# A change to a kernel

A Trainium2 kernel in raw Bass. Each change is traced through the code before it is run; then its result is given, and at the end why.

## The inputs

From the reference program:

~~~python
D_MODEL = 1024
BATCH = 1
SEQ = 256
DEPTH = 2
SSD_EXPAND = 2
SSD_D_INNER = SSD_EXPAND * D_MODEL
SSD_HEAD_DIM = 64
SSD_HEADS = SSD_D_INNER // SSD_HEAD_DIM
SSD_GROUPS = 4
SSD_HEADS_PER_GROUP = SSD_HEADS // SSD_GROUPS
SSD_STATE = 128
SSD_CONV = 4
SSD_CHUNK = 128
SSD_CONV_CH = SSD_D_INNER + 2 * SSD_GROUPS * SSD_STATE
ATTN_HEADS = 16
ATTN_KV_HEADS = 2
ATTN_HEAD_DIM = 64
ATTN_WIDTH = ATTN_HEADS * ATTN_HEAD_DIM
Q_BLOCK = 128
TOPK_MAX = 256
IDX_HEADS = 8
IDX_DIM = 64
ROPE_THETA = 10000.0
MEM_LEN = 256
XATTN_HEADS = 4
XATTN_HEAD_DIM = D_MODEL // XATTN_HEADS
MOE_GROUPS = 4
MOE_EXPERTS_PER_GROUP = 8
MOE_EXPERTS = MOE_GROUPS * MOE_EXPERTS_PER_GROUP
MOE_D_FF = 256
MOE_TOPK_IN_GROUP = 2
RMS_EPS = 1e-6
IN_WIDTHS = (SSD_D_INNER, SSD_CONV_CH, SSD_HEADS, ATTN_WIDTH, ATTN_KV_HEADS * ATTN_HEAD_DIM,
             ATTN_KV_HEADS * ATTN_HEAD_DIM, IDX_HEADS * IDX_DIM, IDX_DIM, IDX_HEADS, D_MODEL, D_MODEL)
D_IN_PROJ = sum(IN_WIDTHS)
def setup_inputs(seed: int = 0) -> dict:
    key = jax.random.key(seed)
    ks = iter(jax.random.split(key, 40))
    def nrm(shape, scale):
        return jax.random.normal(next(ks), shape, F32) * scale
    def gain(shape):
        return 1.0 + nrm(shape, 0.02)
    D, L_ = D_MODEL, DEPTH
    dt0 = jnp.exp(jax.random.uniform(next(ks), (L_, SSD_HEADS), F32)
                  * (np.log(0.1) - np.log(1e-3)).astype(np.float32) + np.float32(np.log(1e-3)))
    dt_bias = dt0 + jnp.log(-jnp.expm1(-dt0))
    a_log = jnp.log(jax.random.uniform(next(ks), (L_, SSD_HEADS), F32, 1.0, 16.0))
    return {
        'x': nrm((BATCH, SEQ, D), 1.0),
        'mem': nrm((BATCH, MEM_LEN, D), 1.0),
        'norm_mix': gain((L_, D)),
        'w_in': nrm((L_, D, D_IN_PROJ), D ** -0.5),
        'conv_w': nrm((L_, SSD_CONV, SSD_CONV_CH), 0.5),
        'conv_b': nrm((L_, SSD_CONV_CH), 0.02),
        'dt_bias': dt_bias,
        'a_log': a_log,
        'd_skip': gain((L_, SSD_HEADS)),
        'ssd_norm': gain((L_, SSD_D_INNER)),
        'w_ssd_o': nrm((L_, SSD_D_INNER, D), SSD_D_INNER ** -0.5),
        'w_attn_o': nrm((L_, ATTN_WIDTH, D), ATTN_WIDTH ** -0.5),
        'w_out': nrm((L_, D, D), D ** -0.5),
        'norm_xattn': gain((L_, D)),
        'norm_mem': gain((L_, D)),
        'w_cq': nrm((L_, D, D), D ** -0.5),
        'w_ckv': nrm((L_, D, 2 * D), D ** -0.5),
        'w_co': nrm((L_, D, D), D ** -0.5),
        'norm_ffn': gain((L_, D)),
        'w_group': nrm((L_, D, MOE_GROUPS), D ** -0.5),
        'b_group': nrm((L_, MOE_GROUPS), 0.01),
        'w_router': nrm((L_, D, MOE_EXPERTS), D ** -0.5),
        'b_router': nrm((L_, MOE_EXPERTS), 0.01),
        'w_gate_e': nrm((L_, MOE_GROUPS, MOE_EXPERTS_PER_GROUP, D, MOE_D_FF), D ** -0.5),
        'w_up_e': nrm((L_, MOE_GROUPS, MOE_EXPERTS_PER_GROUP, D, MOE_D_FF), D ** -0.5),
        'w_down_e': nrm((L_, MOE_GROUPS, MOE_EXPERTS_PER_GROUP, MOE_D_FF, D), MOE_D_FF ** -0.5),
        'norm_final': gain((D,)),
    }
def setup_inputs(seed=0):
    import zlib
    import numpy as np
    out = dict(_drawn_inputs(seed))
    spreads = {}
    factors = {'norm_xattn': 3.751,
     'norm_mem': 3.71,
     'b_router': 2.798,
     'norm_final': 21.92,
     'b_group': 5.451,
     'norm_ffn': 3.015}
    for name, (base, spread) in spreads.items():
        noise = np.random.default_rng([zlib.crc32(name.encode()), seed]).standard_normal(out[name].shape)
        drawn = base * np.exp(spread * noise) if base else spread * noise
        out[name] = __import__('jax').numpy.asarray(drawn.astype(out[name].dtype))
    for name, factor in factors.items():
        out[name] = (out[name] * factor).astype(out[name].dtype)
    return out
~~~

## The kernel

This version passes the check below. Parts that the changes do not touch are left out, as marked.

~~~python
import math
from contextlib import ExitStack
import concourse.bass as bass
from concourse import mybir
F32 = mybir.dt.float32
I32 = mybir.dt.int32
ALU = mybir.AluOpType
ACT = mybir.ActivationFunctionType
AX_X = mybir.AxisListType.X
P = 128
NEG = -1.0e30
TAKEN = -3.0e38
# ... lines 13 to 15 left out
KC = D // P
# ... lines 17 to 20 left out
CC = CH // P
# ... lines 22 to 26 left out
G, E, F = 4, 8, 256
# ... lines 28 to 41 left out
P_CW, P_CB, P_NM, P_NX, P_NE, P_NF, P_SN, P_DTB, P_AL, P_DS, P_BR, P_NFR = (
# ... lines 43 to 56 left out
def make_order():
# ... lines 58 to 98 left out
    o += [("norm", 1), ("ck", 0)] + [("hT", 1, i) for i in range(4)] + [("ck", 1), ("sums", "h")]
    o += [("cv", 0), ("cv", 1), ("cq", 0)]
    o += [("part", ("cq", 1), 0), ("join", ("cq", 1), 0), ("xscore", 0), ("xscore", 1)]
    o += [("part", ("cq", 1), 1), ("xsoft", 0), ("xsoft", 1), ("join", ("cq", 1), 1), ("xprobT", 0), ("xprobT", 1)]
# ... lines 103 to 112 stand in the diff
JOBS_OF = {
    "hT": (1, "both"), "small": (2, "dve"), "kv": (2, "dve"), "xbc": (2, "dve"),
    "acum": (1, "dve"), "kT": (1, "dve"), "kiT": (1, "dve"), "qiT": (1, "act"), "idx": (2, "act"),
    "xT": (1, "act"), "bT": (1, "act"), "cb": (1, "dve"), "qT": (1, "act"), "acumT": (1, "dve"),
    "score": (2, "dve"), "probT": (1, "act"), "pv": (1, "act"), "whole_gate": (2, "act"),
    "yT": (1, "act"), "memT": (1, "act"),
    "xscore": (1, "act"), "xprobT": (1, "act"), "xpv": (1, "dve"), "co": (2, "dve"),
    "hX": (1, "act"), "router": (1, "dve"), "rank": (1, "dve"), "count": (1, "dve"),
# ... lines 121 to 123 left out
SEVEN = {"qi": "h0", "q": "h0", "z": "h0", "gate": "h0", "ssdo": "y", "atto": "att", "wo": "merged", "ck": "mem", "cv": "mem", "cq": "h"}
# ... lines 125 to 127 left out
UNITS = [st[1] if st[0] == "part" else st for st in ORDER
         if st[0] in SEVEN or st[0] == "part" and st[1][0] in SEVEN and st[2] == 0]
# ... lines 130 to 133 left out
    for st in ORDER:
        if st[0] in SEVEN:
# ... lines 136 to 144 left out
        elif st[0] in JOBS_OF:
# ... lines 146 to 150 left out
JOBS = make_jobs()
JOB = {(st, i): k for k, (st, i, _) in enumerate(JOBS)}
OWNER = [own for _, _, own in JOBS]
RANK = [sum(o == OWNER[k] for o in OWNER[:k + 1]) for k in range(len(JOBS))]
DRAINS = {own: OWNER.count(own) for own in ("dve", "act")}
NJ = len(JOBS)
FIRST_GATHER = (4, 5, 6, 7)
# ... lines 158 to 163 left out
CHUNKS = [(st, i) for st in WHOLE if st[0] in CHUNKED for i in range(CHUNKED[st[0]])]
CHUNK = {c: k for k, c in enumerate(CHUNKS)}
W_SLOTS = 4
# ... lines 167 to 172 left out
NCH = len(CHUNKS)
SLOT = [(c - NCH) % W_SLOTS for c in range(NCH)]
NTH = [SLOT[:c].count(SLOT[c]) for c in range(NCH)]
S = 32
BE = 4
NB = E // BE
PARTS = 2
# ... lines 180 to 184 left out
def last_job(c):
    (st, i) = CHUNKS[c]
    if st[0] in SEVEN:
        return JOB[(st, PRODUCTS[-1])]
    return JOB[(st, 1 if JOBS_OF[st[0]][0] == 2 else 0)]
# ... lines 190 to 196 left out
        self.eng, self.sem, self.n = eng, sem, 0
# ... lines 198 to 201 left out
def trunk(nc, x, mem, w_in, w_ssd_o, w_attn_o, w_out, w_cq, w_ckv, w_co, w_group, w_router,
          w_gate, w_up, w_down, params, consts, gain_final, out):
    with ExitStack() as ctx:
        def sb(name, shape, dt=F32):
            return ctx.enter_context(nc.sbuf_tensor(name, shape, dt))
        def sem(name):
            return ctx.enter_context(nc.semaphore(name))
# ... lines 209 to 237 left out
        prm_ffn = sb("prm_ffn", [P, KC])
# ... lines 239 to 266 left out
        xg = cols(big, 0, KC, E * S)
        sel = cols(big, 2048, TT, E * S)
# ... lines 269 to 334 left out
        up_part = [wring[:, 2 * i:2 * i + 2, :, :].rearrange("p (w j) k n -> p w j (k n)", w=1).rearrange("p w j (h m) -> p w (j h) m", h=2)[:, 0]
                   for i in range(PARTS)]
        xn_eighth = xn[:, :, :].rearrange("p t (q c) -> p t c q", c=KC)
# ... lines 338 to 343 left out
        bank = [ctx.enter_context(nc.psum_tensor(f"bank{b}", [P, NCOL], F32)) for b in range(8)]
# ... lines 345 to 348 left out
        w_in_sem = [sem(f"chunk_in{s}") for s in range(W_SLOTS)]
        up_part_in = [sem(f"gate_up_in{i}") for i in range(PARTS)]
# ... lines 351 to 353 left out
        d_in_sem = [sem(f"down_in{i}") for i in range(2 * NB)]
# ... lines 355 to 391 left out
        rstd_rdy = sem("rstd_ready")
        ssq_rdy = sem("y_squares_ready")
        rt_in = sem("router_exponents_ready")
# ... lines 395 to 401 stand in the diff
        qi_rdy = sem("index_queries_roped")
        z_rdy = sem("z_silu_ready")
        g_rdy = sem("gate_sigmoid_ready")
# ... lines 405 to 411 stand in the diff
        sel_rdy = sem("selection_ready")
        gat_s = sem("gathered")
        xgv_rdy = sem("gathered_x_even_blocks")
        xga_rdy = sem("gathered_x_odd_blocks")
        st_rdy = sem("slot_weights_transposed")
        gu_s = sem("gate_up_part_used")
# ... lines 418 to 424 left out
        sct_s = sem("scattered")
        add_s = sem("h_added")
        fin_s = sem("final_of_tile_1_ready")
# ... lines 428 to 433 stand in the diff
            eng.wait_ge(drained_s[OWNER[job]], l * DRAINS[OWNER[job]] + RANK[job])
        def all_drained(eng, l, jobs):
            for own in ("dve", "act"):
                mine = [j for j in jobs if OWNER[j] == own]
                if mine:
                    drained(eng, l, max(mine))
        def landed(l, c):
            return (l * SLOT.count(SLOT[c]) + (NTH[c] + 1)) * 32
        def settle(eng):
            eng.nop(nofuse=True)
        def drain_inc(ins, job):
            ins.then_inc(drained_s[OWNER[job]], 1)
# ... lines 446 to 448 left out
        def passes(eng, engine, l):
            eng.wait_ge(keys_rdy, l + 1)
            settle(eng)
# ... lines 452 to 463 left out
        def _(sp):
# ... lines 465 to 467 left out
            sp.nop().then_inc(gu_s, PARTS)
            sp.nop().then_inc(dn_s, NB)
            sp.nop().then_inc(ds_s, 2 * NB)
            def rows(w, a, b):
                return w.rearrange("(c p) n -> p c n", p=P)[:, :, a:b]
            def chunk(l, c, before):
                st, part = CHUNKS[c]
                kind = st[0]
                if c < W_SLOTS:
                    sp.wait_ge(gu_s, before * (PARTS * NB) + (SLOT[c] // 2 + 1))
# ... lines 478 to 503 left out
            def save_acum(l):
                drained(sp, l, JOB[(("acumT",), 0)])
                settle(sp)
                sp.dma_start(acum_rows[l].rearrange("t h s -> h t s"), acum_turned).then_inc(ac_saved, 16)
            def acum_to_all(l, n):
                t, g = SSD[n]
                if n == 0:
                    sp.wait_ge(ac_saved, l * 16 + 16)
                    settle(sp)
# ... lines 513 to 517 left out
                settle(sp)
                row = acum_rows[l, t, g * HG:(g + 1) * HG, :].rearrange("h s -> (h s)")
                sp.dma_start(mm_[:, (n + 1) % 2, :], bc(row, 0, P)).then_inc(dec_in[n % 2], 16)
            def down(l, u, g, b, i):
                if i == 0:
                    sp.wait_ge(dn_s, u * NB + (b + 1))
                else:
                    sp.wait_ge(ds_s, u * (2 * NB) + (2 * b + 2))
# ... lines 526 to 531 stand in the diff
                        if opening and b == 0 and i == 1:
                            sp.wait_ge(gu_s, u * (PARTS * NB) + (i + 1))
                            settle(sp)
                            src = w_up[l, g, 0:BE].rearrange("j (p k) n -> p j (k n)", p=P)
                            for half, got in enumerate((up_half_in, up_part_in[i])):
                                filled(sp, l, last_job(NCH - PARTS + half))
                                settle(sp)
                                js = slice(half * (BE // 2), (half + 1) * (BE // 2))
                                sp.dma_start(up_part[i][:, js, :], src[:, js, :]).then_inc(got, 16)
                            down(l, u, g, 1, 0)
                            continue
                        if opening and b == 1 and i == 0:
                            src = w_gate[l, g, BE:2 * BE].rearrange("j (p k) n -> p j (k n)", p=P)
                            for half, got in enumerate((gate_half_in, up_part_in[i])):
                                if half == 0:
                                    sp.wait_ge(gate_half_used, l + 1)
                                else:
                                    sp.wait_ge(gu_s, u * (PARTS * NB) + (PARTS * b + i + 1))
                                settle(sp)
# ... lines 551 to 562 stand in the diff
            before = 0
            for l in range(DEPTH):
                sp.wait_ge(prm_used, l + 1)
                settle(sp)
                sp.dma_start(prm[:, :], params[l]).then_inc(prm_in, 16)
                z0 = CHUNK[(("z", 0), 0)]
                ahead_of = {z0 + 2: (0,), z0 + 4: (1, 2), z0 + 5: (3, 4), z0 + 6: (5, 6), z0 + 7: (7,)}
                for c in range(NCH):
                    if c == CHUNK[(("xbc", 4), 0)]:
# ... lines 572 to 574 left out
                    chunk(l, c, before)
                    if c == CHUNK[(("cq", 0), 0)]:
                        filled(sp, l, JOB[(("memT", 3), 0)])
                        settle(sp)
                        src = w_down[l, 1, 0:BE].rearrange("j (k p) n -> p k j n", p=P)
                        sp.dma_start(mix_rows, src[:, 0]).then_inc(mix_in, 16)
                        drained(sp, l, JOB[(GATES[3], 4)])
# ... lines 582 to 592 stand in the diff
                for i in range(1, PLAIN):
                    experts(l, before + i, i, down_ahead=[(0, 0)] if i == 1 else [])
                if l == DEPTH - 1:
                    sp.wait_ge(dn_s, (before + 2) * NB + 1)
                    settle(sp)
                    sp.dma_start(fgain, gain_final).then_inc(fin_in, 16)
                total, after = passes(sp, SP, l)
                with sp.Fori(PLAIN, total) as i:
                    experts(l, before + i, group_of(SP, i))
                before = after
# ... lines 603 to 607 left out
        def _(pool):
# ... lines 609 to 612 left out
            for l in range(DEPTH):
# ... lines 614 to 619 left out
                for n, (t, g) in enumerate(SSD):
                    if n == 0:
                        drained(pool, l, JOB[(("xT", 7), 0)])
# ... lines 623 to 638 left out
                drained(pool, l, JOB[(GATES[3], 4)])
# ... lines 640 to 652 left out
        def _(pe):
# ... lines 654 to 659 left out
            def free(l, job, also=()):
                all_drained(pe, l, list(also) + ([job - 8] if job >= 8 else []))
            def chunk_in(l, c):
                pe.wait_ge(w_in_sem[SLOT[c]], landed(l, c))
            def by_token(l, st, src, width=NCOL, blocks_by=None, tile_by=None, tiles=range(TT), ks=range(KC)):
                c = CHUNK[(st, 0)]
                chunk_in(l, c)
                for t in tiles:
# ... lines 668 to 672 left out
                    elif tile_by:
                        drained(pe, l, tile_by[t])
                    for i in ks:
                        k = (FIRST_BLOCK + i) % KC if blocks_by else i
                        if k in waits and i and k % 2 == 0:
                            drained(pe, l, waits[k])
# ... lines 679 to 682 left out
            def by_channel(l, st, src, made_by=None, after=None, tiles=range(2)):
                c = CHUNK[(st, 0)]
                chunk_in(l, c)
                for j in tiles:
# ... lines 687 to 689 left out
                    for i in range(2):
                        m = (2 * j + i) * P
                        for n in range(KC):
                            k = (2 * FIRST_PAIR + n) % KC
                            if made_by and m == 0 and n in (2, 4, 6):
                                drained(pe, l, JOB[((*made_by, k // 2), 0)])
# ... lines 696 to 731 left out
            def stage(l, st):
# ... lines 733 to 788 left out
                elif kind == "idx":
                    _, t, i = st
                    jobs = [JOB[(st, r)] for r in range(2)]
                    all_drained(pe, l, [JOB[(("kiT",), 0)], JOB[(("qiT", 1), 0)]] + [job - 8 for job in jobs])
# ... lines 793 to 826 left out
                elif kind == "ssd":
# ... lines 828 to 840 left out
                    if t == 0:
                        drained(pe, l, JOB[(("bT",), 0)])
                        ins = nc.tensor.matmul(bank[bank_of(job)][:, :], btok[:, g * SN:(g + 1) * SN], xdtt[:, :],
                                               start=True, stop=True)
                    else:
                        drained(pe, l, JOB[(("ssd", g), 1)])
# ... lines 847 to 849 left out
                elif kind == "score":
                    t, i = PAIRS[st[1]]
                    jobs = [JOB[(st, r)] for r in range(2)]
                    all_drained(pe, l, [JOB[(("qT", 3), 0)], JOB[(("kT",), 0)]] + [job - 8 for job in jobs])
# ... lines 854 to 900 left out
                elif kind == "xscore":
                    pr, t = divmod(st[1], 2)
                    drained(pe, l, JOB[(("cq", pr), 4)])
# ... lines 904 to 912 left out
                elif kind == "xpv":
                    n = st[1]
                    pr, t = divmod(n, 2)
                    drained(pe, l, JOB[(("xprobT", n), 0)])
# ... lines 917 to 925 left out
                elif kind == "hX":
                    _, t, n = st
                    drained(pe, l, JOB[(("co", n), t)])
# ... lines 929 to 933 left out
                    if t == 1 and n == 1:
                        job = JOB[(("router", 1), 0)]
                        free(l, job, [JOB[(("hX", 1, 0), 0)]])
                        router(job, 1, range(KC // 2))
                elif kind == "router":
                    t = st[1]
                    job = JOB[(st, 0)]
                    if t == 0:
                        pe.wait_ge(rwg_rdy, l + 1)
                        free(l, job, [JOB[(("hX", 0, 1), 0)]])
                        ins = router(job, t, range(KC))
                    else:
                        all_drained(pe, l, [JOB[(("hX", 1, 1), i)] for i in range(2)])
                        ins = router(job, t, range(KC // 2, KC))
                    ins.then_inc(filled_s, 1)
                elif kind == "early":
                    _, a, b = st
                    if a == 0:
                        pe.wait_ge(sel0_rdy, l + 1)
# ... lines 953 to 963 stand in the diff
                    us = cols(rt, R_US, TT, G * E)
                    b = bank[bank_of(job)][:, 0:G * E]
                    free(l, job)
# ... lines 967 to 969 left out
                    else:
                        nc.tensor.matmul(b, ones, us[:, 0, :], start=True, stop=False)
                        also = JOB[(("count",), 0)]
# ... lines 973 to 977 left out
                elif kind == "count":
# ... lines 979 to 983 left out
            def router(job, t, ks):
                for k in ks:
                    ins = nc.tensor.matmul(bank[bank_of(job)][:, 0:G + G * E], hT[:, k, t * P:(t + 1) * P], rw[:, k, :],
                                           start=k == 0, stop=k == KC - 1)
                return ins
# ... lines 989 to 994 stand in the diff
                    ins = gather(GATHER, c, 1, False, True)
                    if c % 2:
                        ins.then_inc(gat_s, 1)
            def expert_pass(u, spared, opened=False, early_rows=False):
                x = xg_ahead if early_rows else xg
# ... lines 1000 to 1015 stand in the diff
                        if halved:
                            pe.wait_ge(gate_half_in, (l + 1) * 16)
                        else:
                            pe.wait_ge(up_part_in[i], (u * NB + (b + 1)) * 16)
                        if opened and b == 0 and i == 1:
                            pe.wait_ge(up_half_in, (l + 1) * 16)
                        for k in range(KC):
                            if halved and k == KC // 2:
                                pe.wait_ge(up_part_in[i], (u * NB + (b + 1)) * 16)
                            if b == 0 and i == 0 and k % 4 == 0:
                                pe.wait_ge(xgv_rdy, u * 2 + (k // 4 + 1))
                                pe.wait_ge(xga_rdy, u * 2 + (k // 4 + 1))
                            for j in range(BE):
                                e = (b * BE + j) * S
                                ins = nc.tensor.matmul(bank[b][j * S:(j + 1) * S, i * F:(i + 1) * F], x[:, k, e:e + S],
                                                       up_part[i][:, j, k * F:(k + 1) * F], start=k == 0, stop=k == KC - 1)
# ... lines 1032 to 1037 stand in the diff
                                gather_both(range(KC // 2))
                            else:
# ... lines 1040 to 1055 stand in the diff
                    for k in range(2):
                        rows = drows[2 * b + k]
                        if b or k:
                            pe.wait_ge(d_in_sem[2 * b + k], (u + 1) * 16)
# ... lines 1060 to 1064 left out
                        for n in range(2):
                            for j in range(BE):
                                ins = nc.tensor.matmul(bank[4 + n][j * S:(j + 1) * S, :],
                                                       hidT[:, b, k * P + j * S:k * P + (j + 1) * S],
# ... lines 1069 to 1075 left out
                    for k in range(TT):
                        for n in range(2):
                            if k == 0:
                                pe.wait_ge(yg_s, u * (2 * NB) + (2 * b + n + 1))
                            if b or k:
                                pe.wait_ge(add_s, u * (4 * NB) + (4 * b + 2 * k + n - 1))
# ... lines 1082 to 1084 left out
            before = 0
            for l in range(DEPTH):
# ... lines 1087 to 1095 left out
                before = after
        @block.scalar
        def _(act):
            steps = Steps(act, a_step)
            def products_1_and_5(l, st):
                u = UNITS.index(st)
                prod1, prod5 = temps(st)[:2]
                for p, to, read in ((1, prod1, 6), (5, prod5, 4)):
                    filled(act, l, JOB[(st, p)])
                    if u:
                        drained(act, l, JOB[(UNITS[u - 1], read)])
                    drain_inc(nc.scalar.activation(to, bank[bank_of(JOB[(st, p)])][:, 0:HALF_W], ACT.Copy), JOB[(st, p)])
            def stage(l, st):
                kind = st[0]
                job = JOB.get((st, 0))
                if kind == "norm" and st[1] == 0:
# ... lines 1112 to 1115 left out
                    nc.scalar.activation(xn[:, 1, :], h[:, 1, :], ACT.Copy, scale=st_[:, 19:20]).then_inc(norm1_rdy, 1)
                elif kind == "xn2":
                    t = st[1]
                    act.wait_ge(rstd_rdy, l * NORMS + 5 + t)
                    nc.scalar.activation(xn[:, t, :], h[:, t, :], ACT.Copy,
                                         scale=st_[:, 18 + t:19 + t]).then_inc(norm1_rdy, 1)
                elif kind == "hX":
# ... lines 1123 to 1129 left out
                    drain_inc(nc.scalar.activation(dst, src.rearrange("p (c t) -> p c t", t=P), ACT.Copy), job)
                elif kind == "xbc":
                    for j in range(2):
# ... lines 1133 to 1136 left out
                        for i in range(2):
                            ch = 2 * m + i
                            ins = nc.scalar.activation(conv[:, m % 2, i, :], bank[bank_of(JOB[(st, j)])][:, i * SEQ:(i + 1) * SEQ],
                                                       ACT.Identity, bias=prm[:, P_CB + ch:P_CB + ch + 1],
                                                       scale=prm[:, P_CW + 3 * CC + ch:P_CW + 3 * CC + ch + 1])
# ... lines 1142 to 1156 left out
                elif kind in ("qiT", "xT", "qT", "bT") or kind in SHARED and OWNER[job] == "act":
# ... lines 1158 to 1164 left out
                    else:
                        to, gain = TRANSPOSED[kind], gain_of(st)
                        i = st[-1]
                        if gain is not None:
                            for j in range(2):
                                ins = nc.scalar.activation(to[:, 2 * i + j, :], b[:, j * SEQ:(j + 1) * SEQ], ACT.Copy,
                                                           scale=prm[:, gain + 2 * i + j:gain + 2 * i + j + 1])
# ... lines 1172 to 1174 left out
                    drain_inc(nc.scalar.activation(dst, b, ACT.Copy), job)
# ... lines 1176 to 1190 left out
                elif kind == "sigmoid":
                    g = st[1]
                    drained(act, l, JOB[(("gate", g, 1), 4)])
# ... lines 1194 to 1197 left out
                elif kind == "probT":
# ... lines 1199 to 1202 left out
                    drain_inc(nc.scalar.activation(pT[:, n % 4, :], bank[bank_of(job)][:, :], ACT.Copy), job)
# ... lines 1204 to 1206 left out
                elif kind == "zsilu":
                    n = st[1] * NCOL
                    drained(act, l, JOB[(("z", st[1]), 4)])
# ... lines 1210 to 1224 left out
                elif kind == "decay":
# ... lines 1226 to 1234 left out
                    nc.scalar.activation(m, m, ACT.Exp, scale=-1.0).then_inc(dec_rdy, 1)
                elif kind == "ssd":
                    t, g = SSD[st[1]]
                    if t == 0:
                        job = JOB[(st, 1)]
                        filled(act, l, job)
                        drain_inc(nc.scalar.activation(state[:, g, :], bank[bank_of(job)][:, :], ACT.Copy), job)
# ... lines 1242 to 1256 left out
                elif kind == "xscore":
                    n = st[1]
                    act.wait_ge(sc_rdy, l * (len(ATT) + 4) + (len(ATT) + n + 1))
                    for j in range(2):
                        ins = nc.scalar.activation(xsco[:, n % 4, j * SEQ:(j + 1) * SEQ], bank[bank_of(job)][:, j * SEQ:(j + 1) * SEQ],
                                                   ACT.Exp, bias=nmx[:, n % 4, j:j + 1], scale=XD ** -0.5,
# ... lines 1263 to 1266 left out
                elif kind == "xprobT":
                    filled(act, l, job)
                    drain_inc(nc.scalar.activation(pT[:, st[1] % 4, :], bank[bank_of(job)][:, :], ACT.Copy), job)
                elif kind == "pv":
                    t, i = PAIRS[st[1]]
                    nh = 4 // (t + 1)
# ... lines 1273 to 1286 stand in the diff
                                         accum_out=rt[:, R_GS + t:R_GS + t + 1])
                    nc.scalar.activation(cols(rt, R_EX, TT, G * E)[:, t, :], cols(rt, R_DX, TT, G * E)[:, t, :],
                                         ACT.Exp).then_inc(rt_exp, 1)
            def gathered(u, x, i):
                act.wait_ge(gat_s, u * 5 + (i + 1))
                for c in (2 * i, 2 * i + 1):
# ... lines 1293 to 1306 stand in the diff
                    nc.scalar.activation(hidT[:, b, :], bank[3][:, 0:F], ACT.Copy).then_inc(hTc_s, 1)
                    for n in range(2):
                        act.wait_ge(ds_s, u * (2 * NB) + (2 * b + n + 1 + 2 * NB))
                        if b:
                            act.wait_ge(sct_s, u * (4 * NB) + (n + 3))
                        nc.scalar.activation(yg[:, n * NCOL:(n + 1) * NCOL], bank[4 + n][:, :],
                                             ACT.Copy).then_inc(yg_s, 1)
            before = 0
            for l in range(DEPTH):
# ... lines 1316 to 1319 left out
                expert_pass(before, opened=True)
                for i in range(1, PLAIN):
                    expert_pass(before + i, ahead=i == 1)
# ... lines 1323 to 1325 left out
                before = after
# ... lines 1327 to 1330 left out
            nc.scalar.activation(xn[:, 0, :], xn[:, 0, :], ACT.Copy, scale=st_[:, 18:19]).then_inc(fin_act, 1)
        @block.vector
        def _(dve):
# ... lines 1334 to 1347 left out
            def scale(at, src, dst, tiles=range(TT)):
# ... lines 1349 to 1381 left out
            def join(l, st, half, put):
                prod1, prod5, part2, part3, part4 = temps(st)
                if half == 0:
# ... lines 1385 to 1387 left out
                    drained(dve, l, JOB[(st, 1)])
# ... lines 1389 to 1391 left out
                    drained(dve, l, job)
                    drained(dve, l, JOB[(st, 5)])
# ... lines 1394 to 1403 left out
                drained(dve, l, job)
# ... lines 1405 to 1407 left out
            def combine(l, st, put):
# ... lines 1409 to 1416 left out
                drained(dve, l, JOB[(st, 1)])
# ... lines 1418 to 1423 left out
                drained(dve, l, job)
                drained(dve, l, JOB[(st, 5)])
# ... lines 1426 to 1434 left out
                drained(dve, l, job)
# ... lines 1436 to 1449 left out
            def stage(l, st):
# ... lines 1451 to 1453 left out
                if kind == "norm" and st[1] == 0:
# ... lines 1455 to 1457 left out
                    scale(l * NORMS + 1, h, xn, [0]).then_inc(norm_rdy, 1)
                elif kind == "norm":
                    link(V.tensor_reduce(st_[:, 16:18], st_[:, 0:4].rearrange("p (t n) -> p t n", n=2), AX_X, ALU.add))
                    scale(l * NORMS + 4, h, xn).then_inc(norm_rdy, 1)
# ... lines 1462 to 1495 left out
                elif kind in ("qi", "q"):
# ... lines 1497 to 1501 left out
                    drained(dve, l, JOB[(st, 4)])
# ... lines 1503 to 1506 left out
                elif kind == "join":
                    _, of, half = st
# ... lines 1509 to 1560 left out
                elif kind == "idx":
                    _, t, i = st
                    nk = (t + 1) * P
                    for r in range(2):
                        n = 2 * IDX.index(st) + r
                        drained(dve, l, JOB[(st, r)])
# ... lines 1567 to 1594 left out
                elif kind == "mask":
                    n = st[1]
                    t, g = SSD[n]
                    if n == 0:
                        drained(dve, l, JOB[(("cb", 1), 0)])
# ... lines 1600 to 1689 left out
                elif kind == "part" and st[1][0] == "co":
# ... lines 1691 to 1696 left out
                    drained(dve, l, job)
# ... lines 1698 to 1708 left out
                elif kind == "sums":
                    made = {"h0": [("hT", 0, i) for i in range(4)], "y": [("yT", i) for i in range(8)], "att": [("pv", len(PAIRS) - 1)], "merged": [],
                            "mem": [("memT", i) for i in range(4)], "h": [("hT", 1, i) for i in range(4)]}[st[1]]
                    if made:
                        all_drained(dve, l, [JOB[(m, 0)] for m in made])
                    if st[1] == "merged":
                        drained(dve, l, JOB[(("ssdo", 1), PRODUCTS[-1])])
# ... lines 1716 to 1739 left out
                elif kind == "wo":
# ... lines 1741 to 1748 left out
                    drained(dve, l, JOB[(st, 4)])
# ... lines 1750 to 1797 left out
            def rank(l, t, job, b):
# ... lines 1799 to 1835 left out
            def choose(u, g):
# ... lines 1837 to 1840 left out
                V.tensor_scalar(keys, keys, -float(S), None, ALU.add)
# ... lines 1842 to 1844 left out
            def gathered(u, x, i):
                dve.wait_ge(gat_s, u * 5 + (i + 1))
                for c in (2 * i, 2 * i + 1):
# ... lines 1848 to 1869 stand in the diff
                dve.wait_ge(sel_rdy, u * 2 + 1)
                for k in range(TT):
                    ins = V.tensor_tensor(slots(selw[:, k, :]), slots(sel[:, k, :]), bc(within[:, k, :], 2, S), ALU.mult)
                ins.then_inc(sel_rdy, 1)
                if first_of is not None:
                    count_passes(first_of)
                for i in () if first_of is not None or ahead else (0, 2):
                    gathered(u, xg, i)
                dve.wait_ge(gat_s, u * 5 + 5)
                V.tensor_copy(selT, bank[2][:, :].rearrange("p (b s) -> p b s", b=NB)).then_inc(st_rdy, 1)
                for b in range(NB):
                    if first_of is not None and b == 1:
# ... lines 1882 to 1889 stand in the diff
                        for n in range(2):
                            dve.wait_ge(sct_s, u * (4 * NB) + (4 * b + 2 * k + n + 1))
                            if b:
                                dve.wait_ge(add_s, u * (4 * NB) + (2 * k + n + 1))
                            hh = h[:, k, n * NCOL:(n + 1) * NCOL]
                            V.tensor_tensor(hh, bank[6 + n][:, :], hh, ALU.add).then_inc(add_s, 1)
                dve.wait_ge(add_s, u * (4 * NB) + 4 * NB)
# ... lines 1897 to 1899 left out
            before = 0
            for l in range(DEPTH):
                for st in ORDER:
# ... lines 1903 to 1905 left out
                    if st[0] == "rwg":
                        link(V.tensor_copy(prm_ffn[:, :], prm[:, P_NFR:P_NFR + KC]))
# ... lines 1908 to 1914 left out
                before = after
# ... lines 1916 to 1973 left out
~~~

## The check

Each version is built for the chip and then run in the instruction-level simulator with its race detector on. The run must end, and the outputs must be finite and agree with the reference within bounds. A version can fail by a data race, a semaphore race, a deadlock, NaN or inf, wrong values, a read of memory that it has not written, or a refusal by the build. The simulator fills memory that was never written with NaN and refuses most reads of bytes that still belong to an earlier tile. The race detector takes semaphore waits and drains, with what follows from them, as order. Queue order serves between TensorE's matmuls and transposes, except in the row-tile case below; on another engine it does not order a compute instruction's write after an earlier compute instruction's read, whatever the distance. It also counts as data races, when nothing orders them, two engines on one PSUM bank and 32-partition quadrant, reads included; two matmuls from different row tiles of one tiling mode into one bank and quadrant; and two Pool instructions in which different Q7 cores both read or both write the same 16 partitions, the cores being counted from each operand's start partition. A wait on an engine's compute instruction covers its earlier compute instructions. Most reads of SBUF or PSUM bytes last written under another tensor's name are refused, padding included.

## Change 1, to the kernel above

~~~diff
--- before.py
+++ after.py
@@ -103,10 +103,9 @@
     o += [("xscore", 2), ("xscore", 3), ("xsoft", 2), ("xpv", 0), ("xsoft", 3), ("xpv", 1), ("open", ("co", 0), 0)]
     o += [("xprobT", 2), ("xprobT", 3), ("xpv", 2), ("xpv", 3), ("rwg",)]
     o += [("part", ("co", 0), 0), ("part", ("co", 1), 0), ("open", ("co", 0), 1), ("hX", 0, 0), ("hX", 0, 1)]
-    o += [("part", ("co", 0), 1), ("router", 0), ("open", ("co", 1), 1), ("xn2", 0), ("hX", 1, 0), ("rank", 0)]
-    o += [("part", ("co", 1), 1), ("early", 0, 1), ("hX", 1, 1), ("early", 1, 3), ("half", 0), ("xn2", 1), ("half", 1),
-          ("half", 2), ("router", 1), ("half", 3)]
-    o += [("early", 3, 6), ("rank", 1), ("count",), ("early", 6, 8)]
+    o += [("part", ("co", 0), 1), ("router", 0), ("open", ("co", 1), 1), ("exps", 0), ("xn2", 0), ("hX", 1, 0), ("rank", 0)]
+    o += [("part", ("co", 1), 1), ("early", 0, 2), ("hX", 1, 1), ("router", 1), ("xn2", 1), ("early", 2, 12), ("exps", 1)]
+    o += [("rank", 1), ("count",), ("early", 12, 16)]
     return o
 ORDER = make_order()
 IDX = [st for st in ORDER if st[0] == "idx"]
@@ -395,7 +394,9 @@
         rt_exp = sem("router_exps_ready")
         rwg_rdy = sem("router_weights_gained")
         sel0_rdy = sem("first_selection_of_tile_0_ready")
-        half_s = sem("tile_0_gathered")
+        gat1_s = sem("second_block_gathered_in_first_pass")
+        xgv1_rdy = sem("second_block_x_even_in_first_pass")
+        xga1_rdy = sem("second_block_x_odd_in_first_pass")
         xsum_rdy = sem("sums_of_input_quarters")
         wsum_rdy = sem("sums_of_weight_quarters")
         q_rdy = sem("queries_roped")
@@ -405,7 +406,6 @@
         mem_sq = sem("mem_squares")
         mem_eps = sem("mem_mean_square")
         mem_rstd = sem("mem_rstd_ready")
-        half_rdy = sem("tile_0_gathered_x_ready")
         oh_rdy = sem("onehot_ready")
         keys_rdy = sem("slots_ready")
         kt_rdy = sem("pass_keys_ready")
@@ -428,6 +428,8 @@
         fin_act = sem("final_of_tile_0_ready")
         gained_s = sem("final_gains_applied")
         out_s = sem("stored")
+        def first_gathered(c, b):
+            return bank[FIRST_GATHER[2 * b + c // 4]][:, c % 4 * P:(c % 4 + 1) * P]
         def filled(eng, l, job):
             eng.wait_ge(filled_s, l * NJ + job + 1)
         def drained(eng, l, job):
@@ -526,6 +528,13 @@
                 settle(sp)
                 src = w_down[l, g, b * BE:(b + 1) * BE].rearrange("j (k p) n -> p k j n", p=P)
                 sp.dma_start(drows[2 * b + i][:, :, :], src[:, i]).then_inc(d_in_sem[2 * b + i], 16)
+            def up(l, u, g, b, i):
+                filled(sp, l, last_job(NCH - W_SLOTS + 2 * i + 1))
+                settle(sp)
+                sp.wait_ge(gu_s, u * (PARTS * NB) + (PARTS * b + i + 1))
+                settle(sp)
+                src = (w_gate, w_up)[i][l, g, b * BE:(b + 1) * BE].rearrange("j (p k) n -> p j (k n)", p=P)
+                sp.dma_start(up_part[i][:, :, :], src).then_inc(up_part_in[i], 16)
             def experts(l, u, g, down_ahead=(), opening=False):
                 for b in range(NB):
                     for i in range(PARTS):
@@ -551,12 +560,8 @@
                                 ks = slice(half * (KC // 2) * F, (half + 1) * (KC // 2) * F)
                                 sp.dma_start(up_part[i][:, :, ks], src[:, :, ks]).then_inc(got, 16)
                             continue
-                        filled(sp, l, last_job(NCH - W_SLOTS + 2 * i + 1))
-                        settle(sp)
-                        sp.wait_ge(gu_s, u * (PARTS * NB) + (PARTS * b + i + 1))
-                        settle(sp)
-                        src = (w_gate, w_up)[i][l, g, b * BE:(b + 1) * BE].rearrange("j (p k) n -> p j (k n)", p=P)
-                        sp.dma_start(up_part[i][:, :, :], src).then_inc(up_part_in[i], 16)
+                        if not (opening and b == 0):
+                            up(l, u, g, b, i)
                     for i in range(2):
                         if (b, i) not in down_ahead:
                             down(l, u, g, b, i)
@@ -582,11 +587,14 @@
                         settle(sp)
                         sp.dma_start(rw[:, :, 0:G], rows(w_group[l], 0, G)).then_inc(router_in, 16)
                         sp.dma_start(rw[:, :, G:G + G * E], rows(w_router[l], 0, G * E)).then_inc(router_in, 16)
+                filled(sp, l, last_job(CHUNK[(("cq", 1), 0)]))
+                settle(sp)
+                down(l, before, 0, 0, 0)
+                up(l, before, 0, 0, 0)
                 filled(sp, l, JOB[(("xpv", 3), 0)])
                 settle(sp)
                 drained(sp, l, JOB[(("cq", 1), 4)])
                 settle(sp)
-                down(l, before, 0, 0, 0)
                 down(l, before, 0, 0, 1)
                 down(l, before, 0, 1, 1)
                 experts(l, before, 0, down_ahead=[(0, 0), (0, 1), (1, 0), (1, 1)], opening=True)
@@ -953,11 +961,9 @@
                         pe.wait_ge(norm1_rdy, l * 3 + 2)
                         all_drained(pe, l, [JOB[(("hX", 1, 0), 0)], JOB[(("rank", 0), 0)]])
                     for c in range(a, b):
-                        if c == 4:
+                        if c == KC:
                             all_drained(pe, l, [JOB[(("co", 1), 1)], JOB[(("hX", 1, 1), 0)]])
-                        ins = gather(FIRST_GATHER, c, 0, True, True)
-                        if c % 2:
-                            ins.then_inc(half_s, 1)
+                        first_gather(c % KC, c // KC, 0)
                 elif kind == "rank":
                     t = st[1]
                     job = JOB[(st, 0)]
@@ -989,6 +995,9 @@
             def gather(banks, c, k, start, stop):
                 return nc.tensor.matmul(bank[banks[c // 2]][:, (c % 2) * E * S:(c % 2 + 1) * E * S],
                                         xn_eighth[:, k, c, :], sel[:, k, :], start=start, stop=stop)
+            def first_gather(c, b, t):
+                return nc.tensor.matmul(first_gathered(c, b), xn_eighth[:, t, c, :], sel[:, t, b * P:(b + 1) * P],
+                                        start=t == 0 and c % 4 == 0, stop=t == 1 and c % 4 == 3)
             def gather_both(cs):
                 for c in cs:
                     gather(GATHER, c, 0, True, False)
@@ -1000,16 +1009,14 @@
                 if opened:
                     pe.wait_ge(sel_rdy, u * 2 + 1)
                     for c in range(KC):
-                        pe.wait_ge(half_rdy, l * len(FIRST_GATHER) + c // 2 + 1)
-                        ins = gather(FIRST_GATHER, c, 1, True, True)
+                        ins = first_gather(c, 0, 1)
                         if c % 2:
                             ins.then_inc(gat_s, 1)
                 elif not early_rows:
                     pe.wait_ge(sel_rdy, u * 2 + 1)
                     gather_both(range(KC))
                 if opened:
-                    drained(pe, l, max(k for k in range(NJ) if OWNER[k] == "dve"))
-                    drained(pe, l, max(k for k in range(NJ) if OWNER[k] == "act"))
+                    all_drained(pe, l, [JOB[(("hX", 1, 1), 0)], JOB[(("hX", 1, 1), 1)], JOB[(("router", 1), 0)]])
                 for b in range(NB):
                     for i in range(PARTS):
                         halved = opened and b == 1 and i == 0
@@ -1032,6 +1039,11 @@
                             if opened and b == 0 and i == 0 and k == KC // 2 - 1:
                                 ins.then_inc(gate_half_used, 1)
                         ins.then_inc(gu_s, 1)
+                        if opened and b == 0 and i == 1:
+                            for c in range(KC):
+                                ins = first_gather(c, 1, 1)
+                                if c % 2:
+                                    ins.then_inc(gat1_s, 1)
                         if opened and b == 1:
                             if i == 0:
                                 pe.wait_ge(sel_rdy, u * 2 + 3)
@@ -1040,16 +1052,23 @@
                                 gather_both(range(KC // 2, KC))
                         if b == 0 and i == 0:
                             pe.wait_ge(sel_rdy, u * 2 + 2)
+                            if opened:
+                                drained(pe, l, JOB[(("rank", 1), 0)])
                             for n in range(NB):
                                 for k in range(TT):
                                     ins = nc.tensor.transpose(bank[2][:, n * SEQ + k * P:n * SEQ + (k + 1) * P],
                                                               selw[:, k, n * P:(n + 1) * P], ident)
                             ins.then_inc(gat_s, 1)
                     pe.wait_ge(hid_s, u * NB + (b + 1))
+                    if opened and b == 0:
+                        drained(pe, l, JOB[(("count",), 0)])
                     for k in range(2):
                         ins = nc.tensor.transpose(bank[3][:, k * P:(k + 1) * P], hid[:, b, k * P:(k + 1) * P], ident)
                     ins.then_inc(hT_s, 1)
                     pe.wait_ge(hTc_s, u * NB + (b + 1))
+                    if opened and b == 0:
+                        pe.wait_ge(xgv1_rdy, l * 2 + 2)
+                        pe.wait_ge(xga1_rdy, l * 2 + 2)
                     if opened and b == 1:
                         pe.wait_ge(xgv_rdy, u * 2 + 4)
                         pe.wait_ge(xga_rdy, u * 2 + 4)
@@ -1273,14 +1292,7 @@
                     filled(act, l, job)
                     drain_inc(nc.scalar.activation(qT[:, i * nh:(i + 1) * nh, t * P:(t + 1) * P],
                                                    bank[bank_of(job)][:, 0:nh * P].rearrange("p (h t) -> p h t", t=P), ACT.Copy), job)
-                elif kind == "half":
-                    i = st[1]
-                    act.wait_ge(half_s, l * len(FIRST_GATHER) + i + 1)
-                    for c in (2 * i, 2 * i + 1):
-                        ins = nc.scalar.activation(xg[:, c, :], bank[FIRST_GATHER[i]][:, (c % 2) * E * S:(c % 2 + 1) * E * S],
-                                                   ACT.Copy, scale=prm_ffn[:, c:c + 1])
-                    ins.then_inc(half_rdy, 1)
-                elif kind == "router":
+                elif kind == "exps":
                     t = st[1]
                     act.wait_ge(rt_in, l * TT + t + 1)
                     nc.scalar.activation(cols(rt, R_GE, TT, G)[:, t, :], cols(rt, R_GD, TT, G)[:, t, :], ACT.Exp,
@@ -1293,14 +1305,27 @@
                     ins = nc.scalar.activation(x[:, c, :], bank[GATHER[i]][:, (c % 2) * E * S:(c % 2 + 1) * E * S],
                                                ACT.Copy, scale=prm_ffn[:, c:c + 1])
                 ins.then_inc(xga_rdy, 1)
+            def scale_first(i, b):
+                for c in (2 * i, 2 * i + 1):
+                    ins = nc.scalar.activation(xg[:, c, b * P:(b + 1) * P], first_gathered(c, b),
+                                               ACT.Copy, scale=prm_ffn[:, c:c + 1])
+                return ins
             def expert_pass(u, opened=False, ahead=False):
-                for i in () if opened or ahead else (1, 3):
-                    gathered(u, xg, i)
+                for i in () if ahead else (1, 3):
+                    if opened:
+                        act.wait_ge(gat_s, u * 5 + (i + 1))
+                        scale_first(i, 0).then_inc(xga_rdy, 1)
+                    else:
+                        gathered(u, xg, i)
                 for b in range(NB):
                     if opened and b == 1:
                         gathered(u + 1, xg_ahead, 1)
                     act.wait_ge(gu_s, u * (PARTS * NB) + (PARTS * b + 2 * PARTS))
                     nc.scalar.activation(sil[:, b, :], bank[b][:, 0:F], ACT.Silu).then_inc(sil_s, 1)
+                    if opened and b == 0:
+                        for i in (1, 3):
+                            act.wait_ge(gat1_s, l * len(FIRST_GATHER) + (i + 1))
+                            scale_first(i, 1).then_inc(xga1_rdy, 1)
                     if opened and b == 1:
                         gathered(u + 1, xg_ahead, 3)
                     act.wait_ge(hT_s, u * NB + (b + 1))
@@ -1848,22 +1873,23 @@
                     ins = V.tensor_scalar(x[:, c, :], bank[GATHER[i]][:, (c % 2) * E * S:(c % 2 + 1) * E * S],
                                           prm_ffn[:, c:c + 1], None, ALU.mult)
                 ins.then_inc(xgv_rdy, 1)
+            def scale_first(i, b):
+                for c in (2 * i, 2 * i + 1):
+                    ins = V.tensor_scalar(xg[:, c, b * P:(b + 1) * P], first_gathered(c, b),
+                                          prm_ffn[:, c:c + 1], None, ALU.mult)
+                return ins
             def expert_pass(u, g, first_of=None, ahead=False):
                 keys = cols(rt, R_KY, TT, G * E)[:, :, bass.ds(g * E, E)]
                 within = cols(rt, R_WI, TT, G * E)[:, :, bass.ds(g * E, E)]
                 if first_of is not None:
                     select(1, keys[:, 1, :]).then_inc(sel_rdy, 1)
                     dve.nop().then_inc(kt_rdy, 1)
+                    for i in (0, 2):
+                        dve.wait_ge(gat_s, u * 5 + (i + 2))
+                        scale_first(i, 0).then_inc(xgv_rdy, 1)
                     count_rows(first_of)
                     dve.wait_ge(rt_exp, first_of * TT + 2)
                     slot_weights(1)
-                    for i in range(KC // 2):
-                        dve.wait_ge(half_rdy, first_of * len(FIRST_GATHER) + i + 1)
-                        dve.wait_ge(gat_s, u * 5 + (i + 1))
-                        for c in (2 * i, 2 * i + 1):
-                            ins = V.scalar_tensor_tensor(xg[:, c, :], bank[FIRST_GATHER[i]][:, (c % 2) * E * S:(c % 2 + 1) * E * S],
-                                                         prm_ffn[:, c:c + 1], xg[:, c, :], ALU.mult, ALU.add)
-                        ins.then_inc((xgv_rdy, xga_rdy)[i % 2], 1)
                     V.tensor_scalar(keys, keys, -float(S), None, ALU.add)
                 elif not ahead:
                     choose(u, g)
@@ -1882,8 +1908,14 @@
                         dve.wait_ge(sel_rdy, u * 2 + 2)
                         choose(u + 1, 1)
                         gathered(u + 1, xg_ahead, 0)
+                    if first_of is not None and b == 0:
+                        dve.wait_ge(gat1_s, first_of * len(FIRST_GATHER) + 2)
+                        scale_first(0, 1).then_inc(xgv1_rdy, 1)
                     dve.wait_ge(sil_s, u * NB + (b + 1))
                     V.tensor_tensor(hid[:, b, :], bank[b][:, F:2 * F], sil[:, b, :], ALU.mult).then_inc(hid_s, 1)
+                    if first_of is not None and b == 0:
+                        dve.wait_ge(gat1_s, first_of * len(FIRST_GATHER) + 4)
+                        scale_first(2, 1).then_inc(xgv1_rdy, 1)
                     if first_of is not None and b == 1:
                         gathered(u + 1, xg_ahead, 2)
                     for k in range(TT):
~~~

### Trace

**Step 1, the hunks in order.**
- Order: `("exps", 0)` and `("exps", 1)` are added, the `half` stages go, and `early` now runs over 0..15 as (0,2), (2,12), (12,16).
- Semaphores: `half_s` and `half_rdy` go. `gat1_s`, `xgv1_rdy` and `xga1_rdy` come.
- `first_gathered(c, b)`: a 128-column piece of bank `FIRST_GATHER[2 * b + c // 4]`.
- SP: `up` is factored out. `down(…0,0,0)` and `up(…0,0,0)` move ahead of the `xpv` 3 wait.
- PE `early`: `first_gather(c % KC, c // KC, 0)`, with the bank 6/7 guard moved from c == 4 to c == KC.
- PE pass: tile 1 is added for block 0, then for block 1 after the first up product. There are narrower drains, plus new waits for `rank` 1, `count`, `xgv1_rdy` and `xga1_rdy`.
- ACT: `router` becomes `exps`, and `scale_first` handles i = 1, 3.
- DVE: `scale_first` handles i = 0, 2, and the `scalar_tensor_tensor` merge goes.

**Step 2, bank layout.** `FIRST_GATHER = (4, 5, 6, 7)`.
- Block 0: c = 0..3 lie in bank 4 at columns 0, 128, 256, 384; c = 4..7 lie in bank 5.
- Block 1: c = 0..3 lie in bank 6 and c = 4..7 in bank 7.

Four pieces of 128 fp32 fill 512 columns, exactly one 2 KiB bank. `xg[:, c, b*P:(b+1)*P]` covers experts 4b..4b+3 at S = 32. This matches `e = (b * BE + j) * S` in the gate/up product. Shapes agree.

**Step 3, accumulation flags.** Do four groups in one bank destroy each other? `start=t == 0 and c % 4 == 0` clears the bank's written bits only at c = 0 or 4. Pieces 1..3 then find their bits clear and overwrite. The tile 1 matmuls have start False and add. The Trainium skill's page on PSUM gives this idiom for groups on disjoint columns, with `first_mm` only on the first. Bank 4 opens in `early` (0,2) and stays open through `hX`, `router`, `rank` and `count`. The waits suggest those jobs use other banks: `rank` 1 is drained before bank 2 is written, and `count` before bank 3. `bank_of` is not printed. On these lines the values come out right.

**Step 4, the `early` guards.** At a == 0 the bank guards are `hX` 1,0 and `rank` 0, which formerly protected c = 0..3, that is banks 4 and 5. Now c = 0..7 of block 0 use the same two banks. The old guard at c == 4 protected banks 6 and 7; the new one at c == KC = 8 precedes their first write. The guard moved with the banks.

**Step 5, SP.** Can `up(l, before, 0, 0, 0)` stall a producer? It waits for `last_job(NCH - 4 + 1)` to be filled. That chunk was issued in the preceding loop, as were the router loads. `gu_s` and `dn_s` are opened by the initial nops. In `experts`, `not (opening and b == 0)` skips i = 0, which was already loaded; i = 1 takes its own branch. So `up_part_in[0]` still receives one increment of 16 for b = 0. No cycle shows. The alias of `drows[0]` with earlier buffers is not printed, so the earlier `down` cannot be settled here.

**Step 6, counts in the first pass, u = 0, l = 0.**
- `gat_s`: PE increments at c = 1, 3, 5, 7, reaching 4; the `selw` transposes make 5, which agrees with `u * 5`.
- `gat1_s`: four per layer, agreeing with `l * len(FIRST_GATHER)`.
- `xgv_rdy`: DVE gives 2 (i = 0, 2). `xga_rdy`: ACT gives 2 (i = 1, 3). PE waits for 1 at k = 0 and for 2 at k = 4.
- `xgv1_rdy` and `xga1_rdy`: 2 each, and PE waits for `l * 2 + 2`.

No wait is short of increments. DVE's `rt_exp` wait comes after its block 0 scaling. ACT's `exps` 1 comes before its `expert_pass`. No deadlock appears.

**Step 7, tile 1 of `xn`.** PE's `first_gather(c, 0, 1)` reads `xn` tile 1, written by ACT in `xn2` 1. The printed wait before it is `sel_rdy`. In the old code c = 0 had that plus `half_rdy` ≥ 1, whose ACT instruction preceded `xn2` 1, so the removed wait did not cover this read either. A covering line would be in the omitted PE lines; it remains open and carries no weight.

**Step 8, who reads bank 4.** Can DVE and ACT be in bank 4 together?
- DVE, i = 0: `dve.wait_ge(gat_s, u * 5 + (i + 2))`, so ≥ 2; then `scale_first(0, 0)` reads c = 0, 1. `c // 4` is 0: bank 4, columns 0..255, all 128 partitions.
- ACT, i = 1: `act.wait_ge(gat_s, u * 5 + (i + 1))`, so ≥ 2; then `scale_first(1, 0)` reads c = 2, 3. `c // 4` is 0 again: bank 4, columns 256..511, all 128 partitions.

Both are released by the same PE increment, at c = 3. DVE afterwards raises `xgv_rdy` and ACT raises `xga_rdy`; the printed waits on those two are PE's. Neither engine waits for the other between these reads. DVE's `rt_exp` wait comes later and names an ACT instruction issued before ACT's reads, so it orders nothing here. An omitted wait in front of ACT's pass would have to cover the DVE read of this very pass, and the printed signal for that read goes only to PE.

Disjoint columns do not help. The PSUM page of the Trainium skill says that ScalarE and VectorE reads of one bank and quadrant at once collide, reads against reads included, even at disjoint columns. The check counts the pair as a data race.

**Step 9, the same pairing elsewhere.** i = 2 on DVE and i = 3 on ACT both wait for `gat_s` ≥ 4 and both read bank 5. For block 1, DVE i = 0 and ACT i = 1 both wait for `gat1_s` ≥ 2 and read bank 6; i = 2 and 3 meet in bank 7 at ≥ 4. Formerly `(c % 2) * E * S` gave each i its own bank, and ACT read `FIRST_GATHER[i]` before DVE, ordered by `half_rdy`. That separation went when four pieces were packed per bank. The `i + 2` on DVE guards only PE's writes against DVE's read.

**Step 10, later writes to these banks.** The down product of block 0 writes banks 4 and 5 after PE waited for `xgv_rdy` and `xga_rdy` to reach 2. The scatter into banks 6 and 7 follows the `xgv1_rdy` and `xga1_rdy` waits. PE is ordered after both readers, so the fault is confined to the two readers.

**Step 11, weighing.** Flags, counts and SP order trace clean, and the numbers would probably agree. The unordered DVE and ACT reads of bank 4 in layer 0's first expert pass lack an order on every schedule and come before the pairs in banks 5, 6 and 7. The forecast is a data race reported as a PSUM bank conflict between those reads.

Verdict before the run: it fails with a data race (chance of passing: 4 in 100).

### Result

The version failed with a data race.

~~~text
PsumBankConflict: PSUM bank conflict (core 0): Activation READ(bank4) and the earlier DVE READ(bank4) both use PSUM bank 4, partitions 0-31, and nothing orders them: the earlier instruction is DVE instruction #673 and engine Activation is only synchronized with DVE instructions through #671.
Prior Instruction I-11076 : DVE TensorScalarPtr out=[dt.float32@big_set+256:[[6144, 128], [1, 128]]] in=[dt.float32@bank4_set+128:[[512, 128], [1, 128]], dt.float32@prm_ffn_set+1:[[8, 128], [1, 1]]] op0=AluOpType.mult reverse0=False op1=AluOpType.bypass reverse1=False apply_transpose=False is_tensor_scalar_addr=False is_scalar_tensor_tensor=False is_tensor_tensor_scan=False negate_second_output=False  update:S[gathered_x_even_blocks]++1
Current Instruction I-8493 : ACT Activation wait:S[gathered]>=2 out=[dt.float32@big_set+512:[[6144, 128], [1, 128]]] in=[dt.float32@bank4_set+256:[[512, 128], [1, 128]], 0, dt.float32@prm_ffn_set+2:[[8, 128], [1, 1]], 0] func=ActivationFunctionType.Copy 
Prior Instruction Traceback:
  File
~~~

## Trying a fix

Step 8 found this. DVE #673, c = 1, reads `bank4_set+128`; ACT, c = 2, reads `+256` and knows DVE only through #671. Step 9's pairs in banks 5, 6 and 7 share the slip. Splitting the engines by whole bank needs adjusted waits.

~~~diff
--- before.py
+++ after.py
@@ -1031,5 +1031,5 @@
                                 pe.wait_ge(up_part_in[i], (u * NB + (b + 1)) * 16)
                             if b == 0 and i == 0 and k % 4 == 0:
-                                pe.wait_ge(xgv_rdy, u * 2 + (k // 4 + 1))
+                                pe.wait_ge(xgv_rdy, u * 2 + (2 if opened else k // 4 + 1))
                                 pe.wait_ge(xga_rdy, u * 2 + (k // 4 + 1))
                             for j in range(BE):
@@ -1312,7 +1312,7 @@
                 return ins
             def expert_pass(u, opened=False, ahead=False):
-                for i in () if ahead else (1, 3):
+                for i in () if ahead else (2, 3) if opened else (1, 3):
                     if opened:
-                        act.wait_ge(gat_s, u * 5 + (i + 1))
+                        act.wait_ge(gat_s, u * 5 + 4)
                         scale_first(i, 0).then_inc(xga_rdy, 1)
                     else:
@@ -1324,6 +1324,6 @@
                     nc.scalar.activation(sil[:, b, :], bank[b][:, 0:F], ACT.Silu).then_inc(sil_s, 1)
                     if opened and b == 0:
-                        for i in (1, 3):
-                            act.wait_ge(gat1_s, l * len(FIRST_GATHER) + (i + 1))
+                        for i in (2, 3):
+                            act.wait_ge(gat1_s, l * len(FIRST_GATHER) + 4)
                             scale_first(i, 1).then_inc(xga1_rdy, 1)
                     if opened and b == 1:
@@ -1885,6 +1885,6 @@
                     select(1, keys[:, 1, :]).then_inc(sel_rdy, 1)
                     dve.nop().then_inc(kt_rdy, 1)
-                    for i in (0, 2):
-                        dve.wait_ge(gat_s, u * 5 + (i + 2))
+                    for i in (0, 1):
+                        dve.wait_ge(gat_s, u * 5 + 2)
                         scale_first(i, 0).then_inc(xgv_rdy, 1)
                     count_rows(first_of)
@@ -1915,6 +1915,5 @@
                     V.tensor_tensor(hid[:, b, :], bank[b][:, F:2 * F], sil[:, b, :], ALU.mult).then_inc(hid_s, 1)
                     if first_of is not None and b == 0:
-                        dve.wait_ge(gat1_s, first_of * len(FIRST_GATHER) + 4)
-                        scale_first(2, 1).then_inc(xgv1_rdy, 1)
+                        scale_first(1, 1).then_inc(xgv1_rdy, 1)
                     if first_of is not None and b == 1:
                         gathered(u + 1, xg_ahead, 2)
~~~

DVE now reads only banks 4 and 6, ACT only 5 and 7, each after PE filled the whole bank. All semaphore totals stay. PE needs both DVE increments before k = 0, since c = 0..3 are DVE's, and both of ACT's at k = 4. No wait cycle shows. The main risk is a second fault that the first hid: a left-out guard on `xn` tile 1, or an aliased buffer reached by the earlier loads. Chance of passing: 76 in 100.

The patched version passed the check.

The run bears out that one reading engine per bank of the first gather removes the conflict in both blocks: the two engines' reads stay unordered, but they no longer share a bank; no hunk was tested alone, and the patched version was not run on a chip. "DVE now reads only banks 4 and 6, ACT only 5 and 7" holds for the pieces of the first gather, not for every read: ACT also reads bank 4 for `yg`, and DVE also reads bank 7 when it adds to `h`. The patch cures. It gives up ACT's start after c = 3, and at k = 0 PE still waits for one ACT increment that it does not need.

## Why change 1 failed

The deciding rule, that reads of one bank and quadrant by two engines conflict unless something orders them, stands in the check and on the PSUM page of the Trainium skill. In the kernel before the change each i had a bank of its own, ScalarE alone read it first, and `half_rdy` ordered VectorE after it.

A run of the failing version on a chip would go wrong where the reads overlap: the page gives status 1004 and mostly wrong data for colliding reads, disjoint columns included.

The trace in hindsight. The forecast before the run of the change was right, and step 8 decided it. Step 9's pairs in banks 5, 6 and 7 follow from the same code but were not reported, since the message names only the conflict in bank 4; the patched version has none of them. Steps 3, 5 and 7 left open what rests on left-out lines (`bank_of`, the storage behind `drows[0]`, the wait covering `xn` tile 1). The patch alters none of these places and its version passes, so the check accepts them; about a chip that settles nothing.

To carry over. When a change packs more pieces into one PSUM bank, recompute the bank of each index that two engines share out between them: unordered reads by two engines in one bank and quadrant conflict even at disjoint columns, and waits on the producer alone do not order the two readers. Either an order between the readers or a bank for each removes the conflict.
